# A change to a kernel

A Trainium2 kernel in raw Bass. Each change is traced through the code before it is run; then its result is given, and at the end why.

## The inputs

From the reference program:

~~~python
D_MODEL = 1024
BATCH = 1
SEQ = 128
DEPTH = 1
DEC_BATCH = 1
DEC_SEQ = 2048
PAST_LEN = 256
GRID_W = 64
MIX_WIDTH = D_MODEL
POOL_WINDOWS = (2, 4, 8, 16)
POOL_WIDTH = MIX_WIDTH // 4
POOL_GROUP = POOL_WIDTH // len(POOL_WINDOWS)
ATTN_WIDTH = MIX_WIDTH - POOL_WIDTH
N_HEADS = 6
HEAD_DIM = ATTN_WIDTH // (2 * N_HEADS)
V_DIM = 2 * HEAD_DIM
IN_WIDTH = POOL_WIDTH + 3 * ATTN_WIDTH
N_EXPERTS = 16
CAPACITY_FACTOR = 2
D_EXPERT = D_MODEL
ROPE_BASE = 10000.0
EPS = 1e-6
Q_BLOCK = 128
kernel_name = "hybrid_pool_diffattn_ec_moe_diffusion_step"
_drawn_inputs = setup_inputs
def setup_inputs(seed: int = 0) -> dict:
    key = jax.random.key(seed)
    ks = jax.random.split(key, 32)
    f32 = jnp.float32
    nrm = lambda k, shape, s: jax.random.normal(k, shape, f32) * s
    D = D_MODEL
    return {
        "x_prompt": nrm(ks[0], (BATCH, SEQ, D), 1.0),
        "x_sample": nrm(ks[1], (DEC_BATCH, DEC_SEQ, D), 1.0),
        "cache_k": nrm(ks[2], (DEC_BATCH, DEPTH, PAST_LEN, N_HEADS, 2, HEAD_DIM), 1.0),
        "cache_v": nrm(ks[3], (DEC_BATCH, DEPTH, PAST_LEN, N_HEADS, V_DIM), 1.0),
        "c": nrm(ks[4], (DEC_BATCH, D), 1.0),
        "c_ctx": nrm(ks[5], (D,), 1.0),
        "norm1_g": 1.0 + nrm(ks[6], (DEPTH, D), 0.02),
        "norm2_g": 1.0 + nrm(ks[7], (DEPTH, D), 0.02),
        "w_ada": nrm(ks[8], (DEPTH, D, 6 * D), 0.5 * D ** -0.5),
        "b_ada": nrm(ks[9], (DEPTH, 6 * D), 0.02),
        "w_in": nrm(ks[10], (DEPTH, D, IN_WIDTH), D ** -0.5),
        "q_norm_g": 1.0 + nrm(ks[11], (DEPTH, HEAD_DIM), 0.02),
        "k_norm_g": 1.0 + nrm(ks[12], (DEPTH, HEAD_DIM), 0.02),
        "lambda_q1": nrm(ks[13], (DEPTH, HEAD_DIM), 0.1),
        "lambda_k1": nrm(ks[14], (DEPTH, HEAD_DIM), 0.1),
        "lambda_q2": nrm(ks[15], (DEPTH, HEAD_DIM), 0.1),
        "lambda_k2": nrm(ks[16], (DEPTH, HEAD_DIM), 0.1),
        "subln_g": 1.0 + nrm(ks[17], (DEPTH, V_DIM), 0.02),
        "w_pool": nrm(ks[18], (DEPTH, len(POOL_WINDOWS), POOL_GROUP, POOL_GROUP), POOL_GROUP ** -0.5),
        "pool_scale": 1.0 + nrm(ks[19], (DEPTH, POOL_WIDTH), 0.1),
        "w_out": nrm(ks[20], (DEPTH, MIX_WIDTH, D), MIX_WIDTH ** -0.5),
        "w_router": nrm(ks[21], (DEPTH, D, N_EXPERTS), D ** -0.5),
        "w_gate": nrm(ks[22], (DEPTH, N_EXPERTS, D, D_EXPERT), D ** -0.5),
        "w_up": nrm(ks[23], (DEPTH, N_EXPERTS, D, D_EXPERT), D ** -0.5),
        "w_down": nrm(ks[24], (DEPTH, N_EXPERTS, D_EXPERT, D), D_EXPERT ** -0.5),
    }
def setup_inputs(seed=0):
    import zlib
    import numpy as np
    out = dict(_drawn_inputs(seed))
    spreads = {}
    factors = {'cache_k': 6.348,
     'cache_v': 5.296,
     'norm1_g': 2.875,
     'norm2_g': 8.0,
     'q_norm_g': 8.0,
     'k_norm_g': 3.16,
     'lambda_q1': 8.0,
     'lambda_k1': 8.0,
     'lambda_q2': 8.0,
     'lambda_k2': 8.0,
     'subln_g': 8.0,
     'pool_scale': 4.328}
    for name, (base, spread) in spreads.items():
        noise = np.random.default_rng([zlib.crc32(name.encode()), seed]).standard_normal(out[name].shape)
        drawn = base * np.exp(spread * noise) if base else spread * noise
        out[name] = __import__('jax').numpy.asarray(drawn.astype(out[name].dtype))
    for name, factor in factors.items():
        out[name] = (out[name] * factor).astype(out[name].dtype)
    return out
~~~

## The kernel

This version passes the check below. Parts that the changes do not touch are left out, as marked.

~~~python
from contextlib import ExitStack
import numpy as np
import concourse.bass as bass
from concourse import mybir
F32 = mybir.dt.float32
F32R = mybir.dt.float32r
BF16 = mybir.dt.bfloat16
U32 = mybir.dt.uint32
ALU = mybir.AluOpType
ACT = mybir.ActivationFunctionType
AX = mybir.AxisListType.X
P = 128
D = 1024
KD = D // P
T = 2048
TP = 128
NS = T // P
NT = NS + 1
# ... lines 19 to 28 left out
NE = 16
CAP = 2 * T // NE
CAPP = 2 * TP // NE
SLOTS = CAPP + CAP
PAD = 8
MODS = 6 * D
# ... lines 35 to 47 left out
        self.h, self.j, self.odd, self.first = h, j, odd, first
# ... lines 49 to 73 left out
class Event:
    def __init__(self, sem, per, par=None, sync=None):
        self.sem, self.par, self.sync = sem, par, sync
# ... lines 77 to 84 left out
    def before(self, s):
        if s.j is None:
            return self.start[(s.h, s.i)]
        base = self.start[(s.h, s.first + s.odd)]
        pair = self.per[(s.h, s.first)] + self.per[(s.h, s.first + 1)]
        return base + pair * s.j if pair else base
    def wait(self, eng, s, k=0):
# ... lines 92 to 101 left out
PIECE = KD * 3 * P // PIECES
# ... lines 103 to 107 left out
        for odd in range(2):
# ... lines 109 to 111 left out
def stage_heads(nc, g, io, outs, held):
# ... lines 113 to 115 left out
    TGROUPS = [[0, 1]] + [list(range(b, b + 4)) for b in range(2, BLOCKS, 4)]
# ... lines 117 to 119 left out
    with ExitStack() as ctx:
        def sb(name, shape, dt=F32):
            return ctx.enter_context(nc.sbuf_tensor(name, shape, dt))
        def lent(name, width):
            with nc.sbuf_tensor(name, [P, width], F32) as x:
                return x[:]
        def sem(name):
            sems.append(held.enter_context(nc.semaphore(name)))
            return sems[-1]
# ... lines 129 to 227 left out
        qT_dram = nc.dram_tensor("qT_d", (2, NS, P, 2 * P), F32).ap()
# ... lines 229 to 282 left out
        w_in, w_hi, w_lo = sem("w_in_h"), sem("w_hi"), sem("w_lo")
# ... lines 284 to 317 left out
        def _(sp):
# ... lines 319 to 321 left out
            def load_queries(t, prior):
                if t.front == "sample":
# ... lines 324 to 330 left out
                    turned = qT_dram[(t.h - 1) % 2, bass.ds(t.i, 1)].rearrange("o p c -> (o p) c")
                    sp.dma_start(qT[:, t.par, 0:2 * P].bitcast(F32), turned).then_inc(qT_in[t.par].sem, 16)
                    for a in range(2):
                        sp.dma_start(qT[HD * a:HD * a + HD, t.par, 2 * P:4 * P].bitcast(F32),
                                     turned[HD - HD * a:P - HD * a]).then_inc(qT_in[t.par].sem, 16)
# ... lines 336 to 349 left out
            def load_weights(h, parts=range(3)):
                if h:
                    sp.wait_ge(w_hi, PIECES * h)
# ... lines 353 to 469 left out
            def load_first_halves(s):
# ... lines 471 to 473 left out
                bias = io["b_ada"][0, 2 * D:MODS].rearrange("(i j c) -> j i c", j=4, c=64)
                for j in range(4):
                    for b in range(2):
                        dst = bias2[32 * j + b:32 * j + b + 1].rearrange("p (i c) -> p i c", c=64)
                        sp.dma_start(dst, bias[j:j + 1]).then_inc(mod2_in, 16)
# ... lines 479 to 543 left out
        def _(pe):
# ... lines 545 to 610 left out
            def weighted(s, n):
# ... lines 612 to 619 left out
                for m, b in enumerate(blocks):
                    vals = v[:, head % 2, b, :] if s.back == "sample" else vp[:, head % 2, :]
# ... lines 622 to 633 left out
            def project(s, ks):
                if ks[0] == 0:
# ... lines 636 to 640 left out
                    if s.zero:
                        pe.wait_ge(w_hi, PIECES * (s.h + 1))
# ... lines 643 to 862 left out
        def _(act):
            def copy_turned(s, n):
# ... lines 865 to 870 left out
                nc.scalar.copy(aT[:, n % 2, 0:w_], ps_t[:, n % 2, 0:w_]).then_inc(aT_act.sem, 1)
            def exps(s, c, some=slice(None)):
# ... lines 873 to 875 left out
                for n, (lo, hi) in list(enumerate(groups_of(s)))[some]:
# ... lines 877 to 882 left out
                    nc.scalar.activation(out, src, ACT.Exp, bias=negm[:, s.par, c:c + 1], scale=HD ** -0.5,
                                         accum_out=acc).then_inc(exp_done.sem, 1)
            def squares_kq(s):
                qk_copied.wait(act, s)
                ms_done.wait(act, s)
                for j in range(4):
                    nc.scalar.activation(qk2[:, j, :], qk[:, j, :], ACT.Square,
                                         accum_out=sq4[:, j:j + 1]).then_inc(sq_done.sem, 1)
                sq_done.wait(act, s, 4)
                r4_done.wait(act, s)
                nc.scalar.activation(ms4[:], sq4[:], ACT.Copy, bias=EPS, scale=1.0 / HD).then_inc(ms_done.sem, 1)
            def keep_half(s):
                ada2_done.wait(act, s, 1)
                nc.scalar.copy(mod2[:, bass.ds(64 * s.i, 64)], ps_m[:, 0:64]).then_inc(mod2_done.sem, 1)
            def square_out(s):
                o_done.wait(act, s, 1)
                oms_done.wait(act, s)
                nc.scalar.activation(o_sq[:], o[:], ACT.Square, accum_out=oss[:]).then_inc(o_sq_done.sem, 1)
            def split_kq(s):
                rot_done.wait(act, s, 1)
                kq_ready.wait(act, s)
                nc.scalar.copy(parts[:, :, 0, :].bitcast(F32R), rot[:]).then_inc(hi_done.sem, 1)
            def split_past(s):
# ... lines 906 to 908 left out
                nc.scalar.copy(past_parts[:, :, :, 0, :].bitcast(F32R), past[:]).then_inc(past_hi, 1)
# ... lines 910 to 915 left out
            def copy_projected(s):
# ... lines 917 to 919 left out
                nc.scalar.copy(qk[:].rearrange("p j d -> p (j d)"), projected(s)[:, 0:2 * P]).then_inc(qk_copied.sem, 1)
# ... lines 921 to 927 left out
                nc.scalar.copy(dst, projected(s)[:, 2 * P:3 * P]).then_inc(v_copied.sem, 1)
            def split_piece(s):
                act.wait_ge(w_in, 48 * (s.h + 2))
                qkv_ready.wait(act, Slot(s.h, 1))
                nc.scalar.copy(flat(w[:, (s.h + 1) % 2, 0])[:, bass.ds(PIECE * piece_of(s), PIECE)],
                               w_raw[:].rearrange("p k c n -> p (k c n)")[:, bass.ds(PIECE * piece_of(s), PIECE)]
                               ).then_inc(w_hi, 1)
            def square_rows(t):
# ... lines 936 to 938 left out
                nc.scalar.activation(junk[t >= 3], xt[:, t % 4, :], ACT.Square, accum_out=ss[:, t:t + 1]).then_inc(ss_done, 1)
            def copy_spread(j):
                act.wait_ge(rows_ready, 2 - j)
                for half in range(2):
                    src = (ps_s[:, half * 512:half * 512 + 512], ps_t[:, half, :])[j]
                    nc.scalar.copy(rows_s[:, j, half * 512:half * 512 + 512], src).then_inc(rows_copied, 1)
            def copy_prompt(n):
                j, half = 1 - n // 2, n % 2
                act.wait_ge(rows_p_ready, n + 1)
                nc.scalar.copy(rows_p[:, j, half * 512:half * 512 + 512], ps_m[:]).then_inc(rows_p_copied, 1)
# ... lines 949 to 957 left out
            def copy_pool(t):
# ... lines 959 to 961 left out
                nc.scalar.copy(p_tok[:, t % 2, :], ps_s[:, 2048:2048 + POOL]).then_inc(p_copied, 1)
            def high_pooled(n):
# ... lines 964 to 967 left out
                nc.scalar.activation(cat_of(n)[:, :, 0, :].bitcast(F32R), mixed_at(n).rearrange("p (t c) -> p t c", c=P),
                                     ACT.Copy, scale=pscale[:, n % 2:n % 2 + 1]).then_inc(catp_hi, 1)
            def copy_kq(s):
                kq_ready.wait(act, s, 1)
                qT_saved[s.par].wait(act, s)
                nc.scalar.copy(qT_out[:, s.par, :], ps_t[:, 1, 0:2 * P]).then_inc(kq_copied.sem, 1)
                nc.scalar.copy(kT[:, 0, :, PAST + P * (s.i - 1):PAST + P * s.i],
                               ps_t[:, 1, 2 * P:4 * P].rearrange("p (c n) -> p c n", c=2)).then_inc(kq_copied.sem, 1)
            def copy_pT(s):
# ... lines 977 to 980 left out
                nc.scalar.copy(dst, ps_t[:, 0, 2 * P:4 * P].rearrange("p (f n) -> p f n", f=2)).then_inc(pT_copied, 1)
# ... lines 982 to 985 left out
            def split_rest(h):
                act.wait_ge(w_in, 48 * (h + 1))
                for n in range(PIECES):
                    sl = slice(PIECE * n, PIECE * n + PIECE)
                    nc.scalar.copy(flat(w[:, h % 2, 0])[:, sl], w_raw[:].rearrange("p k c n -> p (k c n)")[:, sl]).then_inc(w_hi, 1)
# ... lines 991 to 1030 left out
            def body(s):
# ... lines 1032 to 1058 left out
                if s.h == H - 1 and s.j is None and s.i == NS - 1:
                    act.wait_ge(blk_zero, 5)
                    nc.scalar.copy(scT_wide[:, :, 0:2], scT[:]).then_inc(c_silu, 1)
# ... lines 1062 to 1076 left out
            nc.scalar.copy(wp[:, 0], wp_raw).then_inc(wp_hi, 1)
# ... lines 1078 to 1091 left out
        def _(pool):
# ... lines 1093 to 1096 left out
            def rotate(s):
# ... lines 1098 to 1105 left out
                nc.gpsimd.tensor_tensor(cosp[:], qkn[:], t[:, 0], ALU.mult).then_inc(cos_done.sem, 1)
                def halves(x, b):
                    return x.rearrange("p j (a b c) -> p (j a) b c", a=2, b=2)[:, :, b, :]
                for b in range(2):
                    nc.gpsimd.tensor_tensor(halves(sinp[:], b), halves(qkn[:], 1 - b), halves(t[:, 1], b),
                                            ALU.mult).then_inc(sin_done.sem, 1)
# ... lines 1112 to 1117 left out
                nc.gpsimd.tensor_tensor(rot[:], cosp[:], sinp[:], ALU.add).then_inc(rot_done.sem, 1)
# ... lines 1119 to 1153 left out
            nc.gpsimd.affine_select(out=g.ident[:], in_=g.ident[:], compare_op=ALU.not_equal, fill=1.0, base=0,
                                    pattern=[[-1, P]], channel_multiplier=1).then_inc(g.consts, 1)
# ... lines 1156 to 1162 left out
            nc.gpsimd.memset(pT[:, :, PAD + T:LP], 0.0).then_inc(pads_zero, 1)
# ... lines 1164 to 1170 left out
        def _(dve):
            def coefficient(s):
# ... lines 1173 to 1175 left out
                nc.vector.tensor_reduce(l[:], sums, AX, ALU.add).then_inc(l_sum.sem, 1)
# ... lines 1177 to 1180 left out
                nc.vector.scalar_tensor_tensor(coef[:], l[:, 0:1], rl[:, 1:2], neglam[:], ALU.mult,
                                               ALU.mult).then_inc(coef_done.sem, 1)
                coef_done.wait(dve, s, 1)
            def mix(s, n):
                if s.back == "sample":
                    lo, hi = TGROUPS[n][0] * P, (TGROUPS[n][-1] + 1) * P
# ... lines 1187 to 1189 left out
                nc.vector.scalar_tensor_tensor(a, b, coef[:], a, ALU.mult, ALU.add).then_inc(mixed.sem, 1)
            def maximum(s, c, n):
                lo, hi = groups_of(s)[n]
# ... lines 1193 to 1195 left out
                nc.vector.tensor_reduce(mx[:, c, n:n + 1], ps_s[:, at:at + hi - lo], AX, ALU.max).then_inc(mx_part.sem, 1)
            def negate(s, c):
# ... lines 1198 to 1202 left out
                nc.vector.tensor_scalar(negm[:, s.par, c:c + 1], mxc[:, c:c + 1], -HD ** -0.5, None,
                                        ALU.mult).then_inc(negm_done.sem, 1)
            def normal_kq(s):
# ... lines 1206 to 1208 left out
                nc.vector.tensor_tensor(qkn[:], qk[:], r4[:].rearrange("p (j o) -> p j o", o=1).broadcast_to([P, 4, HD]),
                                        ALU.mult).then_inc(qkn_done.sem, 1)
# ... lines 1211 to 1230 left out
            def split_piece(s):
                dve.wait_ge(w_hi, PIECES * (s.h + 1) + piece_of(s) + 1)
                sl = bass.ds(PIECE * piece_of(s), PIECE)
                nc.vector.tensor_tensor(flat(w[:, (s.h + 1) % 2, 1])[:, sl],
                                        w_raw[:].rearrange("p k c n -> p (k c n)")[:, sl],
                                        flat(w[:, (s.h + 1) % 2, 0])[:, sl].bitcast(F32), ALU.subtract).then_inc(w_lo, 1)
            def evacuate(s):
# ... lines 1238 to 1240 left out
                nc.vector.tensor_scalar(o[:], ps_m[:, 0:P], rl[:, 0:1], None, ALU.mult).then_inc(o_done.sem, 1)
            def mean_square(s):
                o_sq_done.wait(dve, s, 1)
                orr_done.wait(dve, s)
                nc.vector.tensor_scalar(oms[:], oss[:], 1.0 / P, EPS, ALU.mult, ALU.add).then_inc(oms_done.sem, 1)
            def normal_out(s):
                orr_done.wait(dve, s, 1)
                oT_ready.wait(dve, s)
                nc.vector.tensor_scalar(on[:], o[:], orr[:], None, ALU.mult).then_inc(on_done.sem, 1)
            def split_out(s):
                oT_ready.wait(dve, s, 1)
                cat_saved[s.par].wait(dve, s, 0)
                turned = out_at(s)
                nc.vector.tensor_scalar(cat[:, s.par, 0, :], turned, sg[:], None, ALU.mult).then_inc(o_hi.sem, 1)
# ... lines 1255 to 1258 left out
            def mod_rows(n):
# ... lines 1260 to 1264 left out
                nc.vector.tensor_tensor(mod[:, 512 * n:512 * n + 512], ps_s[:, 512 * n:512 * n + 512],
                                        mod[:, 512 * n:512 * n + 512], ALU.add).then_inc(mod_done, 1)
            def means(t):
                dve.wait_ge(ss_done, t + 1)
                nc.vector.tensor_scalar(ms[:, t:t + 1], ss[:, t:t + 1], 1.0 / D, EPS, ALU.mult, ALU.add).then_inc(msx_done, 1)
            def scale_rows(t):
# ... lines 1271 to 1276 left out
                nc.vector.scalar_tensor_tensor(xt[:, t % 4, :], xt[:, t % 4, :], rinv[:, t:t + 1], rows[:, 0, :], ALU.mult,
                                               ALU.mult).then_inc(xs_done, 1)
                dve.wait_ge(xs_done, 2 * t + 1)
                nc.vector.tensor_tensor(xt[:, t % 4, :], xt[:, t % 4, :], rows[:, 1, :], ALU.add).then_inc(xs_done, 1)
# ... lines 1281 to 1286 left out
            def make_tab(s):
# ... lines 1288 to 1295 left out
                for n in range(2):
                    ins = nc.vector.tensor_tensor(
# ... lines 1298 to 1302 left out
            def linked(ins):
                made[0] += 1
                ins.then_inc(chain, 1)
            def settled():
                dve.wait_ge(chain, made[0])
            def pool_sums(n):
# ... lines 1309 to 1329 left out
                for side, at, wanted in ((0, PAD, t0 in (0, NS)), (1, size, t0 in (NS - 2, NS))):
                    for r, x in ((0, one), (64, two)):
                        if wanted:
                            linked(nc.vector.tensor_tensor(x[r:r + 64, at:at + PAD], x[r:r + 64, at:at + PAD],
                                                           edge[r:r + 64, fc, side, :], ALU.mult))
                settled()
                if 2 <= n < LATE:
                    dve.wait_ge(mix_ready, n - 1)
                for r, x in ((0, one), (64, two)):
                    nc.vector.scalar_tensor_tensor(pooled_of(n)[r:r + 64, :], x[r:r + 64, PAD:PAD + size],
                                                   inv_w[r:r + 64, fc:fc + 1], src[r:r + 64, PAD:PAD + size],
                                                   ALU.mult, ALU.subtract).then_inc(pooled_done, 1)
                dve.wait_ge(pooled_done, 2 * (n + 1))
            def low_pooled(n):
                dve.wait_ge(catp_hi, n + 1)
                nc.vector.scalar_tensor_tensor(cat_of(n)[:, :, 1, :].bitcast(F32R),
                                               mixed_at(n).rearrange("p (t c) -> p t c", c=P),
                                               pscale[:, n % 2:n % 2 + 1], cat_of(n)[:, :, 0, :], ALU.mult,
                                               ALU.subtract).then_inc(catp_lo, 1)
            def split_rest(h):
                for n in range(PIECES):
                    sl = slice(PIECE * n, PIECE * n + PIECE)
                    dve.wait_ge(w_hi, PIECES * h + n + 1)
                    nc.vector.tensor_tensor(flat(w[:, h % 2, 1])[:, sl], w_raw[:].rearrange("p k c n -> p (k c n)")[:, sl],
                                            flat(w[:, h % 2, 0])[:, sl].bitcast(F32), ALU.subtract).then_inc(w_lo, 1)
# ... lines 1355 to 1375 left out
            def add_bias(s):
                dve.wait_ge(mod2_in, 16 * 8)
                mod2_done.wait(dve, s)
                nc.vector.tensor_tensor(mod2, mod2, bias2, ALU.add).then_inc(mod2_done.sem, 1)
# ... lines 1380 to 1476 left out
            nc.vector.tensor_reduce(quarter, g.ident[:].rearrange("p (j c) -> p c j", j=4), AX, ALU.add).then_inc(picked, 1)
            dve.wait_ge(picked, 1)
            for b in range(2):
                nc.vector.tensor_copy(picker[:, b, :], quarter[:, b:b + 1].broadcast_to([P, P])).then_inc(picked, 1)
            dve.wait_ge(b_in, 16)
            nc.vector.tensor_scalar(mod[0:2, D:2 * D], mod[0:2, D:2 * D], 1.0, None, ALU.add).then_inc(picked, 1)
            for n in range(4):
                mod_rows(n)
                if n >= 2:
                    half = slice(512 * n - D, 512 * n - D + 512)
                    dve.wait_ge(g1_in, 16)
                    dve.wait_ge(mod_done, n + 1)
                    nc.vector.tensor_tensor(g1row[:, half], mod[:, 512 * n:512 * n + 512], g1row[:, half],
                                            ALU.mult).then_inc(a_row, 1)
# ... lines 1491 to 1501 left out
            nc.vector.tensor_tensor(lam_prod, pairs[:, :, 0, :], pairs[:, :, 1, :], ALU.mult).then_inc(lam_step, 1)
            dve.wait_ge(lam_step, 1)
            nc.vector.tensor_reduce(lam2[:], lam_prod, AX, ALU.add).then_inc(lam_step, 1)
# ... lines 1505 to 1507 left out
            nc.vector.tensor_scalar(neglam[:], neglam[:], -LAMBDA_INIT, None, ALU.add).then_inc(lam_step, 1)
            nc.vector.tensor_scalar(sg[:], sg_raw[:], 1.0 - LAMBDA_INIT, None, ALU.mult).then_inc(lam_step, 1)
# ... lines 1510 to 1519 left out
def stage_output(nc, g, io, outs, held):
    LOOP_FROM, LOOP_PAIRS = 3, 6
    sems = []
    with ExitStack() as ctx:
        def sb(name, shape, dt=F32):
            return ctx.enter_context(nc.sbuf_tensor(name, shape, dt))
        def sem(name):
            sems.append(held.enter_context(nc.semaphore(name)))
            return sems[-1]
# ... lines 1529 to 1561 left out
        def run_tiles(eng, body):
            for t in range(LOOP_FROM):
                body(t, t % 2, 0, t // 2)
            with eng.Fori(0, LOOP_PAIRS) as j:
                for odd in range(2):
                    t = LOOP_FROM + 2 * j + odd
                    body(t, (LOOP_FROM + odd) % 2, 0, j + (LOOP_FROM + odd) // 2)
# ... lines 1569 to 1668 left out
        def _(dve):
# ... lines 1670 to 1673 left out
            def make_rows(b):
                dve.wait_ge(gate_in if b else rows_in, 16 * 4)
                nc.vector.scalar_tensor_tensor(rows[:, b, 2, :], rows[:, b, 2, :], 1.0, g2[:], ALU.add,
                                               ALU.mult).then_inc(rows_made, 1)
                dve.wait_ge(rows_made, b + 1)
            def softmax(t):
# ... lines 1680 to 1683 left out
                nc.vector.tensor_scalar(nmax[:], lmax[:], -1.0, None, ALU.mult).then_inc(nmax_done, 1)
# ... lines 1685 to 1688 left out
                nc.vector.tensor_scalar(dst, lexp[:], lrec[:], None, ALU.mult).then_inc(aff_done, 1)
            def body(t, par, prompt, before):
# ... lines 1691 to 1696 left out
                for half in range(2):
                    sl = slice(512 * half, 512 * half + 512)
                    nc.vector.tensor_tensor(x1[:, par, sl], ps_y[:, par, half, :], rows[:, prompt, 0, sl],
                                            ALU.mult).then_inc(gated, 1)
                wait_positive(dve, x_in[par], 16 * before + 16)
                wait_positive(dve, gated, 2 * t + 2)
                nc.vector.tensor_tensor(x1[:, par, :], x1[:, par, :], xt[:, par, :], ALU.add).then_inc(x1_done, 1)
# ... lines 1704 to 1708 left out
                nc.vector.tensor_scalar(ms[:, par:par + 1], ss[:, par:par + 1], 1.0 / D, EPS, ALU.mult,
                                        ALU.add).then_inc(ms_done, 1)
# ... lines 1711 to 1713 left out
                nc.vector.scalar_tensor_tensor(h2[:, par, :], x1[:, par, :], rinv[:, par:par + 1],
                                               rows[:, prompt, 2, :], ALU.mult, ALU.mult).then_inc(scaled, 1)
                wait_positive(dve, scaled, t + 1)
                nc.vector.tensor_tensor(h2[:, par, :], h2[:, par, :], rows[:, prompt, 1, :], ALU.add).then_inc(h2_done, 1)
# ... lines 1718 to 1720 left out
        def _(act):
            for k in range(KD):
                act.wait_ge(wraw_in[k], 16)
                nc.scalar.copy(w[:, 0, k, :], w_raw[:, k, :]).then_inc(whi, 1)
            def exponentials(t):
                wait_positive(act, nmax_done, t + 1)
                wait_positive(act, aff_done, t)
                nc.scalar.activation(lexp[:], ps_l[:, 0:NE], ACT.Exp, bias=nmax[:], accum_out=lsum[:]).then_inc(lexp_done, 1)
            def copies(t):
                wait_positive(act, logits_ready, t)
                for half in range(2):
                    wait_positive(act, h2T_ready, 2 * t + half + 1)
                    nc.scalar.copy(h2T[:, 4 * half:4 * half + 4, :],
                                   ps_t[:, half, :].rearrange("p (k c) -> p k c", c=P)).then_inc(h2T_done, 1)
            def body(t, par, prompt, before):
# ... lines 1736 to 1741 left out
                nc.scalar.activation(junk[:], x1[:, par, :], ACT.Square, accum_out=ss[:, par:par + 1]).then_inc(ss_done, 1)
# ... lines 1743 to 1748 left out
                wait_positive(pool, ms_done, t + 1)
                wait_positive(pool, scaled, t - 1)
                nc.gpsimd.tensor_tensor(rinv[:, par:par + 1], ms[:, par:par + 1], g.nhalf[:, 0:1],
                                        ALU.pow).then_inc(rinv_done, 1)
            clear_spent(pool, spent)
            run_tiles(pool, body)
RAW, RING, EARLY = 4, 3, 3
def open_weights(nc, g, ctx):
    g.raw = ctx.enter_context(nc.sbuf_tensor("e_raw", [P, RAW, 2048], F32))
    g.ew = ctx.enter_context(nc.sbuf_tensor("e_w", [P, RING, 2, 2048], F32R))
    g.h2p = ctx.enter_context(nc.sbuf_tensor("h2_prompt", [P, D], F32))
    g.gate2 = ctx.enter_context(nc.sbuf_tensor("gate2", [P, 2, D], F32))
    g.raw_in = [ctx.enter_context(nc.semaphore(f"raw_in{q}")) for q in range(RAW)]
    g.w_hi, g.w_lo, g.h2p_in, g.gate2_in = (
        ctx.enter_context(nc.semaphore(n)) for n in ("e_whi", "e_wlo", "h2p_in", "gate2_in"))
def slab_source(io, e, s):
    name, q = ("w_down", s - 8) if s >= 8 else ("w_gate" if s % 2 == 0 else "w_up", s // 2)
# ... lines 1766 to 1772 stand in the diff
            return ctx.enter_context(nc.sbuf_tensor(name, shape, dt))
        def sem(name):
            sems.append(held.enter_context(nc.semaphore(name)))
            return sems[-1]
        ones = sb("ones", [P, 2, P], BF16)
# ... lines 1778 to 1784 stand in the diff
        same = sb("same", [P, P], BF16)
        lane = sb("lane", [P, P], U32)
        lane2 = sb("lane2", [P, P], U32)
        offset = sb("offset", [P, 2], U32)
        cand = sb("cand", [P, 2], U32)
        bound = sb("bound", [P, 2], U32)
        digit = sb("digit", [P, 2], U32)
        mask = sb("mask", [P, NT, NE], BF16)
        above = sb("above", [P, NT, NE])
        equal = sb("equal", [P, NT, NE], BF16)
        room = sb("room", [P, 2, NE])
        pick = sb("pick", [P, NT, NE])
        sel = sb("sel", [P, NT, NE], BF16)
        rest = sb("rest", [P, NT, NE])
        ps_c = ctx.enter_context(nc.psum_tensor("ps_c", [P, 512], F32))
        ps_r = ctx.enter_context(nc.psum_tensor("ps_r", [P, NS, NE], F32))
        pad_r = ctx.enter_context(nc.psum_tensor("pad_r", [P, 256], F32))
        ps_rp = ctx.enter_context(nc.psum_tensor("ps_rp", [P, 512], F32))
        ps_w = ctx.enter_context(nc.psum_tensor("ps_w", [P, 4, 512], F32))
# ... lines 1804 to 1809 stand in the diff
        block = ctx.enter_context(nc.Block())
        @block.sync
        def _(sp):
            for s in range(RAW):
                sp.dma_start(g.raw[:, s, :].rearrange("p (k n) -> p k n", n=256), slab_source(io, 0, s)
                             ).then_inc(g.raw_in[s], 16)
            sp.dma_start(g.h2p[:], g.h2[NS * P:NT * P, :]).then_inc(g.h2p_in, 16)
            sp.dma_start(g.gate2[:, 0, :], g.mod[0, 5 * D:6 * D].partition_broadcast(P)).then_inc(g.gate2_in, 16)
            sp.dma_start(g.gate2[:, 1, :], g.mod[1, 5 * D:6 * D].partition_broadcast(P)).then_inc(g.gate2_in, 16)
        def over_tiles(x, n):
            return x.rearrange("p (o e) -> p o e", o=1).broadcast_to([P, n, NE])
        @block.vector
        def _(dve):
            made = [0]
            def linked(ins):
                made[0] += 1
                ins.then_inc(step, 1)
            def settled():
                dve.wait_ge(step, made[0])
            linked(nc.vector.memset(caps[:, 0:1], float(CAP)))
            linked(nc.vector.memset(caps[:, 1:2], float(CAPP)))
            linked(nc.vector.memset(cand[:], 0))
            for n in range(2):
                rows = slice(8 * n, 8 * n + 8 + n)
                src = g.aff[:, rows, :].rearrange("p t (o e) -> p t o e", o=1)
                nc.vector.tensor_copy(wide[:, rows], src.broadcast_to([P, 8 + n, STEPS, NE])).then_inc(spread, 1)
            dve.wait_ge(made_lanes, 2)
            linked(nc.vector.tensor_scalar(lane2[:], lane[:], NE - 1, None, ALU.bitwise_and))
            linked(nc.vector.tensor_scalar(offset[:, 1:2], offset[:, 0:1], 4, 3 * (ROUNDS - 1), ALU.logical_shift_right,
# ... lines 1839 to 1870 stand in the diff
            settled()
            linked(nc.vector.tensor_copy(wide[:, 0, :, :].rearrange("p k e -> p (k e)").bitcast(U32), cand[:, 0:1].broadcast_to([P, P])))
            linked(nc.vector.tensor_copy(wide[:, 1, :, :].rearrange("p k e -> p (k e)").bitcast(U32), cand[:, 1:2].broadcast_to([P, P])))
            wide_done = made[0]
            dve.wait_ge(th_ready, 1)
            for n, rows in enumerate((slice(0, NS), slice(NS, NT))):
                th = over_tiles(ps_c[:, P * n + P:P * n + P + NE], rows.stop - rows.start)
                linked(nc.vector.tensor_tensor(mask[:, rows, :], g.aff[:, rows, :], th, ALU.is_gt))
                linked(nc.vector.tensor_tensor(equal[:, rows, :], g.aff[:, rows, :], th, ALU.is_equal))
            settled()
            masks_done = made[0]
            linked(nc.vector.tensor_copy(above[:], mask[:]))
            dve.wait_ge(counted, 1)
            linked(nc.vector.tensor_scalar(room[:].rearrange("p b e -> p (b e)"), ps_c[:, 0:2 * NE], -1.0, float(CAP),
                                           ALU.mult, ALU.add))
            settled()
            dve.wait_ge(ranks, 1)
            linked(nc.vector.tensor_tensor(pick[:, 0:NS, :], ps_r[:], over_tiles(room[:, 0, :], NS), ALU.is_lt))
            linked(nc.vector.tensor_tensor(pick[:, NS, :], ps_rp[:, 0:NE], room[:, 1, :], ALU.is_lt))
            settled()
            linked(nc.vector.tensor_tensor(pick[:], pick[:], equal[:], ALU.mult))
            settled()
            linked(nc.vector.tensor_tensor(sel[:], pick[:], above[:], ALU.add))
            sel_done = made[0]
            settled()
            linked(nc.vector.tensor_copy(g.vals[:, :, :, 2], g.aff[:]))
            settled()
            linked(nc.vector.tensor_tensor(rest[:], g.aff[:], g.vals[:, :, :, 2], ALU.subtract))
            settled()
            linked(nc.vector.tensor_copy(g.vals[:, :, :, 3], rest[:]))
            settled()
            linked(nc.vector.tensor_tensor(g.vals[:, :, :, 4], rest[:], g.vals[:, :, :, 3], ALU.subtract))
            dve.wait_ge(ranks, 2)
            linked(nc.vector.scalar_tensor_tensor(g.place[:, 0:NS, :], ps_r[:], 1.0, sel[:, 0:NS, :], ALU.add, ALU.mult))
            linked(nc.vector.scalar_tensor_tensor(g.place[:, NS, :], ps_rp[:, 0:NE], 1.0, sel[:, NS, :], ALU.add,
                                                  ALU.mult))
            settled()
            g.sel_steps = (wide_done, masks_done, sel_done)
        @block.gpsimd
        def _(pool):
            nc.gpsimd.iota(lane[:], [[1, P]], base=P, channel_multiplier=-1).then_inc(made_lanes, 1)
            nc.gpsimd.iota(offset[:, 0:1], [[0, 1]], base=0, channel_multiplier=1).then_inc(made_lanes, 1)
            for n, value in enumerate((1.0, float(RATIO))):
                nc.gpsimd.memset(ones[:, n, :], value).then_inc(set_up, 1)
            pool.wait_ge(set_up, 2)
# ... lines 1916 to 1930 stand in the diff
                for n in range(4):
                    if n % 2 == 0:
                        pool.wait_ge(step, g.round_steps[2 * s + n // 2])
                    sl = slice(512 * n, 512 * n + 512)
                    nc.gpsimd.tensor_tensor(g.ew[:, s, 1, sl], g.raw[:, s, sl], g.ew[:, s, 0, sl].bitcast(F32),
# ... lines 1936 to 1950 stand in the diff
            def count():
                for t in range(NS):
                    nc.tensor.matmul(ps_c[:, 0:NE], ones[:, 0, :], mask[:, t, :], start=(t == 0), stop=(t == NS - 1))
                return nc.tensor.matmul(ps_c[:, NE:2 * NE], ones[:, 1, :], mask[:, NS, :], start=True, stop=True)
            def turn(n):
                pe.wait_ge(spread, n // 2 + 1 if n < 4 else 2)
                for t in range(4 * n, min(4 * n + 4, NT)):
                    at = (t % 4) * P
                    mm = nc.tensor.transpose(ps_w[:, n, at:at + P] if n < 4 else ps_rp[:, 0:P],
                                             wide[:, t].rearrange("p k e -> p (k e)"), g.ident[:])
                mm.then_inc(turned, 1)
            def rank(m, unit):
                nc.tensor.matmul(ps_r[:], tri[:, 0, :], m[:, 0:NS, :], start=True, stop=False, skip_group_check=True)
                for t in range(NS - 1):
                    later = m[:, t:t + 1, :].broadcast_to([P, NS - 1 - t, NE])
                    nc.tensor.matmul(ps_r[:, t + 1:NS, :], ones[:, 0, :], later, start=False, stop=(t == NS - 2),
                                     skip_group_check=True)
# ... lines 1968 to 1971 left out
            for r in range(ROUNDS):
# ... lines 1973 to 1984 left out
def stage_experts(nc, g, io, outs):
# ... lines 1986 to 1988 left out
    with ExitStack() as ctx:
        def sb(name, shape, dt=F32):
            return ctx.enter_context(nc.sbuf_tensor(name, shape, dt))
        def sem(name):
            sems.append(ctx.enter_context(nc.semaphore(name)))
            return sems[-1]
        raw, w, h2p, gate2 = g.raw, g.ew, g.h2p, g.gate2
        hot = sb("hot", [P, NS, CAP], BF16)
# ... lines 1997 to 2003 left out
        i_next = sb("i_next", [P, 3], U32)
        i_cur = sb("i_cur", [P, 3], U32)
# ... lines 2006 to 2017 left out
        raw_in, w_hi, w_lo, h2p_in, gate2_in = g.raw_in, g.w_hi, g.w_lo, g.h2p_in, g.gate2_in
        sems.extend(raw_in + [w_hi, w_lo, h2p_in, gate2_in])
# ... lines 2020 to 2046 left out
        def _(sp):
            def body(e, before, more):
                for s in range(0 if before else RAW, SLABS):
# ... lines 2050 to 2055 left out
                    sp.dma_start(raw[:, s % RAW, :].rearrange("p (k n) -> p k n", n=256), slab_source(io, e, s)
                                 ).then_inc(raw_in[s % RAW], 16)
            run_experts(sp, body)
        @block.gpsimd
        def _(pool):
# ... lines 2061 to 2071 left out
            def scatter(e, more):
# ... lines 2073 to 2078 left out
                for n in range(3):
# ... lines 2080 to 2083 left out
                    nc.gpsimd.indirect_dma_start(dst, bass.IndirectOffsetOnAxis(i_cur[0:rows, n:n + 1], 0),
                                                 y[0:rows, n, :], None, compute_op=ALU.add).then_inc(added, 16)
# ... lines 2086 to 2095 left out
        def _(pe):
# ... lines 2097 to 2125 left out
            def turn_back(e, d):
# ... lines 2127 to 2129 left out
                for f in range(2):
                    at = ((2 * d + f) % 4) * P
                    for m, (c0, wd) in enumerate(TILES):
# ... lines 2133 to 2203 left out
        def _(act):
            def split(e, s, more):
                if isinstance(e, int) and e == 0 and s < EARLY:
# ... lines 2207 to 2211 left out
                wait_positive(act, raw_in[s % RAW], 16 * (3 * e + s // RAW + 1))
                wait_read(act, e, s - RING)
                nc.scalar.copy(w[:, s % RING, 0, :], raw[:, s % RAW, :]).then_inc(w_hi, 1)
            def picked(p):
                act.wait_ge(xTp_ready, p + 1)
                nc.scalar.copy(xTp[:, :, 0, 2 * p:2 * p + 2, :].rearrange("p e k c -> p k e c"), picked_at(p)
                               ).then_inc(xTp_hi, 1)
            def place_prompt(e):
# ... lines 2220 to 2223 left out
                nc.scalar.copy(xT[:, :, :, 0:CAPP], src).then_inc(xT_placed, 1)
            def turned(e, p):
                wait_positive(act, xT_ready, PAIRS * e + p + 1)
                nc.scalar.copy(xT[:, 0, 2 * p:2 * p + 2, CAPP:], turned_at(e, p)).then_inc(xT_hi, 1)
            def body(e, before, more):
                for s in range(SLABS):
                    split(e, s + 2, more)
                    if s < 8:
# ... lines 2232 to 2236 left out
                        else:
                            wait_positive(act, h32_done, 4 * e + q + 1)
                            nc.scalar.copy(hid[:, 0, 2 * q:2 * q + 2, :], h32[:]).then_inc(hid_hi, 1)
                    else:
                        d = s - 8
                        wait_positive(act, yT_turned, 4 * e + d - 1)
                        for f in range(2):
                            wait_positive(act, yT_ready, 8 * e + 2 * d + f + 1)
                            nc.scalar.copy(yT[:, d % 2, f, :], ps_gu[:, 2 * (d % 2) + f, 0:SLOTS]).then_inc(yT_copied, 1)
                            if more and f == 0:
                                turned(e + 1, d)
# ... lines 2248 to 2252 left out
            for p in range(PAIRS):
                turned(0, p)
            run_experts(act, body)
        @block.vector
        def _(dve):
            def one_hot(e):
                wait_positive(dve, listed, e)
                at = g.place[:, :, bass.ds(e, 1)]
                nc.vector.tensor_tensor(hot[:], g.slots[:].rearrange("p (o c) -> p o c", o=1).broadcast_to([P, NS, CAP]),
                                        at[:, 0:NS].broadcast_to([P, NS, CAP]), ALU.is_equal).then_inc(hot_done, 1)
                nc.vector.tensor_tensor(hot_p[:], g.slots[:, 0:CAPP],
                                        at[:, NS].broadcast_to([P, CAPP]), ALU.is_equal).then_inc(hot_done, 1)
                nc.vector.tensor_copy(vcur[:], g.vals[:, :, bass.ds(e, 1), :].rearrange("p t o c -> p t (o c)")
                                      ).then_inc(hot_done, 1)
            def first_hot():
                for t in range(NS):
                    ins = nc.vector.tensor_scalar(hot[:, t, :], g.slots[:], place_0[:, t:t + 1], None, ALU.is_equal)
                ins.then_inc(hot_done, 1)
                nc.vector.tensor_tensor(hot_p[:], g.slots[:, 0:CAPP], g.place[:, NS, 0:1].broadcast_to([P, CAPP]),
                                        ALU.is_equal).then_inc(hot_done, 1)
            def read_list(e):
# ... lines 2274 to 2280 left out
                nc.vector.scalar_tensor_tensor(i_next[:], found[:, :, 1], float(P), found[:, :, 0], ALU.mult,
                                               ALU.add).then_inc(idx_done, 1)
                nc.vector.tensor_tensor(gsum[:], found[:, :, 3], found[:, :, 4], ALU.add).then_inc(gs1, 1)
                wait_positive(dve, gs1, e + 1)
                nc.vector.tensor_tensor(g_next[:], found[:, :, 2], gsum[:], ALU.add).then_inc(gs2, 1)
            def move_list(e):
# ... lines 2287 to 2289 left out
                nc.vector.tensor_tensor(i_cur[:], i_next[:], g.tile_off[:], ALU.subtract).then_inc(moved, 1)
                nc.vector.tensor_copy(g_cur[:], g_next[:]).then_inc(moved, 1)
            def split(e, s, more):
                if isinstance(e, int) and e == 0 and s < EARLY:
# ... lines 2294 to 2298 left out
                wait_positive(dve, w_hi, SLABS * e + s + 1)
                nc.vector.tensor_tensor(w[:, s % RING, 1, :], raw[:, s % RAW, :], w[:, s % RING, 0, :].bitcast(F32),
                                        ALU.subtract).then_inc(w_lo, 1)
            def picked(p):
                dve.wait_ge(xTp_hi, p + 1)
                hi, lo = (xTp[:, :, a, 2 * p:2 * p + 2, :].rearrange("p e k c -> p k e c") for a in range(2))
                nc.vector.tensor_tensor(lo, picked_at(p), hi.bitcast(F32), ALU.subtract).then_inc(xTp_lo, 1)
            def turned(e, p):
                wait_positive(dve, xT_hi, PAIRS * e + p + 1)
                hi, lo = (xT[:, a, 2 * p:2 * p + 2, CAPP:] for a in range(2))
                nc.vector.tensor_tensor(lo, turned_at(e, p), hi.bitcast(F32), ALU.subtract).then_inc(xT_lo, 1)
# ... lines 2310 to 2313 left out
            def result(e, half):
                wait_positive(dve, yT_turned, 4 * e + 2 * half + 2)
                wait_positive(dve, moved, 2 * e + 2)
                for m in range(3):
                    rows = CAPP if m == 0 else P
                    sl = slice(512 * half, 512 * half + 512)
                    nc.vector.scalar_tensor_tensor(y[0:rows, m, sl], ps_d[0:rows, m, :], g_cur[0:rows, m:m + 1],
                                                   gate2[0:rows, int(m == 0), sl], ALU.mult, ALU.mult).then_inc(y_done, 1)
            def body(e, before, more):
                for s in range(SLABS):
# ... lines 2324 to 2332 left out
                    if s < 8 and s % 2 == 1:
# ... lines 2334 to 2337 left out
                        nc.vector.tensor_tensor(h32[:], sg_[:], ps_gu[:, 2:4, 0:SLOTS], ALU.mult).then_inc(h32_done, 1)
# ... lines 2339 to 2341 left out
                    if s >= 8 and more:
                        turned(e + 1, s - 8)
                if not more:
                    result(e, 1)
            nc.vector.memset(found[:], float(NS)).then_inc(found_set, 1)
            nc.vector.tensor_copy(place_0[:], g.place[:, 0:NS, 0]).then_inc(found_set, 1)
            nc.vector.tensor_copy(vcur[:], g.vals[:, :, 0, :]).then_inc(hot_done, 1)
            dve.wait_ge(found_set, 2)
            first_hot()
            nc.vector.tensor_tensor(hot_all[:], g.slots[:, 0:CAPP].rearrange("p (o c) -> p o c", o=1).broadcast_to(
                [P, NE, CAPP]), g.place[:, NS, :].rearrange("p (e o) -> p e o", o=1).broadcast_to([P, NE, CAPP]),
# ... lines 2353 to 2356 left out
            for p in range(PAIRS):
                turned(0, p)
            dve.wait_ge(gate2_in, 32)
            run_experts(dve, body)
def build(nc, io, outs, stop=None):
# ... lines 2362 to 2367 left out
    with ExitStack() as ctx:
        def sb(name, shape, dt=F32):
            return ctx.enter_context(nc.sbuf_tensor(name, shape, dt))
# ... lines 2371 to 2380 left out
        g.slots = sb("slots", [P, CAP], BF16)
        g.vals = sb("vals", [P, NT, NE, 5], BF16)
        g.tile_off = sb("tile_off", [P, 3])
# ... lines 2384 to 2418 left out
def kernel(**inputs):
# ... lines 2420 to 2425 left out
    io = {name: nc.dram_tensor(name, a.shape, F32, kind="ExternalInput").ap() for name, a in arrays.items()}
# ... lines 2427 to 2430 left out
~~~

## The check

Each version is built for the chip and then run in the instruction-level simulator with its race detector on. The run must end, and the outputs must be finite and agree with the reference within bounds. A version can fail by a data race, a semaphore race, a deadlock, NaN or inf, wrong values, a read of memory that it has not written, or a refusal by the build. The simulator fills memory that was never written with NaN and refuses most reads of bytes that still belong to an earlier tile. The race detector takes semaphore waits and drains, with what follows from them, as order. Queue order serves between TensorE's matmuls and transposes, except in the row-tile case below; on another engine it does not order a compute instruction's write after an earlier compute instruction's read, whatever the distance. It also counts as data races, when nothing orders them, two engines on one PSUM bank and 32-partition quadrant, reads included; two matmuls from different row tiles of one tiling mode into one bank and quadrant; and two Pool instructions in which different Q7 cores both read or both write the same 16 partitions, the cores being counted from each operand's start partition. A wait on an engine's compute instruction covers its earlier compute instructions. Most reads of SBUF or PSUM bytes last written under another tensor's name are refused, padding included.

## Change 1, to the kernel above

~~~diff
--- before.py
+++ after.py
@@ -1766,7 +1766,7 @@
     src = io[name][0].rearrange("e (k p) n -> e p k n", p=P)
     return src[bass.ds(e, 1), :, :, 256 * q:256 * q + 256].rearrange("o p k n -> (o p) k n")
 def stage_select(nc, g, io, held):
-    ROUNDS, STEPS = 10, 8
+    ROUNDS, STEPS, SIGNED, LIFT = 10, 8, 1024, 2.0 ** 100
     sems = []
     with ExitStack() as ctx:
         def sb(name, shape, dt=F32):
@@ -1778,7 +1778,11 @@
         tri = sb("tri", [P, 2, P], BF16)
         wide = sb("wide", [P, NT, STEPS, NE])
         affT = sb("affT", [P, NT * P])
+        odd = sb("odd", [P, SIGNED])
         passing = sb("passing", [P, T], BF16)
+        signs = sb("signs", [P, SIGNED], BF16)
+        sign_sum = sb("sign_sum", [P, 1])
+        lifted = sb("lifted", [P, 1])
         count_s = sb("count_s", [P, 2])
         caps = sb("caps", [P, 2])
         ind = sb("ind", [P, 2], BF16)
@@ -1804,6 +1808,8 @@
         set_up, tri_made = sem("set_up"), sem("tri_made")
         spread, turned, turned_s, turned_p, made_lanes = (sem(n) for n in ("spread", "sel_turned", "sel_act", "sel_dve", "made_lanes"))
         tried, judged, found_digit, th_ready, counted = (sem(n) for n in ("tried", "judged", "found_digit", "th_ready", "counted"))
+        odd_made, bound_made, lift_done, tallied, halved = (
+            sem(n) for n in ("odd_made", "bound_made", "lift_done", "tallied", "halved"))
         step, ranks, iotas, low_part = sem("sel_step"), sem("ranks"), sem("iotas"), sem("low_part")
         RATIO = CAP // CAPP
         spent, g.spent = g.spent, sems
@@ -1839,32 +1845,48 @@
                                            ALU.logical_shift_left))
             settled()
             linked(nc.vector.tensor_scalar(same[:], lane2[:], 0.0, None, ALU.is_equal))
-            linked(nc.vector.tensor_copy(bound[:], offset[:, 1:2].broadcast_to([P, 2])))
+            nc.vector.tensor_copy(bound[:], offset[:, 1:2].broadcast_to([P, 2])).then_inc(bound_made, 1)
+            dve.wait_ge(bound_made, 1)
             settled()
             linked(nc.vector.memset(same[0:NE, :], 0.0))
-            for n in (1, 3):
-                dve.wait_ge(turned, n + 1)
-                nc.vector.tensor_copy(affT[:, 512 * n:512 * n + 512], ps_w[:, n, :]).then_inc(turned_p, 1)
-            dve.wait_ge(turned_p, 2)
-            dve.wait_ge(turned_s, 3)
+            for n in range(2):
+                dve.wait_ge(turned_s, n + 1)
+                nc.vector.tensor_scalar(odd[:, 512 * n:512 * n + 512].bitcast(U32), affT[:, 512 * n:512 * n + 512].bitcast(U32),
+                                        1, None, ALU.bitwise_or).then_inc(odd_made, 1)
+            dve.wait_ge(turned, 4)
+            nc.vector.tensor_copy(affT[:, 512 * 3:512 * 4], ps_w[:, 3, :]).then_inc(turned_p, 1)
+            dve.wait_ge(turned_p, 1)
+            dve.wait_ge(turned_s, 4)
             round_steps = []
             for r in range(ROUNDS):
                 shift = 3 * (ROUNDS - 1 - r)
+                shared = r + 1 < ROUNDS
                 settled()
-                for n, (lo, hi) in enumerate(((0, T), (T, NT * P))):
+                for n, (lo, hi) in enumerate(((SIGNED if shared else 0, T), (T, NT * P))):
                     linked(nc.vector.tensor_scalar(passing[:, 0:hi - lo], affT[:, lo:hi], bound[:, n:n + 1].bitcast(F32), None,
                                                    ALU.is_ge, ALU.add, accum_out=count_s[:, n:n + 1]))
                     settled()
+                if shared:
+                    dve.wait_ge(tallied, r + 1)
+                    linked(nc.vector.tensor_scalar(caps[:, 0:1], sign_sum[:], 0.5, float(CAP - SIGNED // 2), ALU.mult, ALU.add))
+                    settled()
                 nc.vector.tensor_tensor(ind[:], count_s[:], caps[:], ALU.is_ge).then_inc(tried, 1)
-                if r + 1 < ROUNDS:
+                if shared:
                     linked(nc.vector.tensor_scalar(offset[:, 1:2], offset[:, 1:2], 3, None, ALU.logical_shift_right))
+                if r:
+                    linked(nc.vector.tensor_tensor(cand[:], digit[:], cand[:], ALU.bitwise_or))
                 dve.wait_ge(judged, r + 1)
+                if r + 2 == ROUNDS:
+                    linked(nc.vector.memset(caps[:, 0:1], float(CAP)))
+                settled()
                 linked(nc.vector.tensor_scalar(digit[:], ps_c[:, 0:2], float(1 << shift), None, ALU.mult))
                 settled()
-                if r + 1 < ROUNDS:
-                    linked(nc.vector.scalar_tensor_tensor(bound[:], digit[:], offset[:, 1:2], cand[:], ALU.bitwise_or,
-                                                          ALU.bitwise_or))
-                linked(nc.vector.tensor_tensor(cand[:], digit[:], cand[:], ALU.bitwise_or))
+                if shared:
+                    nc.vector.scalar_tensor_tensor(bound[:], digit[:], offset[:, 1:2], cand[:], ALU.bitwise_or,
+                                                   ALU.bitwise_or).then_inc(bound_made, 1)
+                    dve.wait_ge(bound_made, r + 2)
+                else:
+                    linked(nc.vector.tensor_tensor(cand[:], digit[:], cand[:], ALU.bitwise_or))
                 if r >= 1:
                     round_steps.append(made[0])
             g.round_steps = round_steps
@@ -1916,15 +1938,6 @@
             for n in range(2):
                 nc.gpsimd.affine_select(out=tri[:, n, :], in_=ones[:, n, :], compare_op=ALU.is_gt, fill=0.0, base=0,
                                         pattern=[[1, P]], channel_multiplier=-1).then_inc(tri_made, 1)
-            nc.gpsimd.iota(g.slots[:], [[1, CAP]], base=1, channel_multiplier=0,
-                           allow_small_or_imprecise_dtypes=True).then_inc(iotas, 1)
-            nc.gpsimd.iota(g.vals[:, :, :, 0], [[0, NT], [0, NE]], base=0, channel_multiplier=1,
-                           allow_small_or_imprecise_dtypes=True).then_inc(iotas, 1)
-            nc.gpsimd.iota(g.vals[:, :, :, 1], [[1, NT], [0, NE]], base=0, channel_multiplier=0,
-                           allow_small_or_imprecise_dtypes=True).then_inc(iotas, 1)
-            nc.gpsimd.memset(g.tile_off[:], 0.0).then_inc(iotas, 1)
-            pool.wait_ge(iotas, 4)
-            nc.gpsimd.memset(g.tile_off[:, 0:1], float(T)).then_inc(iotas, 1)
             clear_spent(pool, spent)
             for s in range(EARLY):
                 pool.wait_ge(g.w_hi, s + 1)
@@ -1936,15 +1949,36 @@
                                             ALU.subtract).then_inc(low_part, 1)
                 pool.wait_ge(low_part, 4 * s + 4)
                 pool.sem_inc(g.w_lo, 1)
+            nc.gpsimd.iota(g.slots[:], [[1, CAP]], base=1, channel_multiplier=0,
+                           allow_small_or_imprecise_dtypes=True).then_inc(iotas, 1)
+            nc.gpsimd.iota(g.vals[:, :, :, 0], [[0, NT], [0, NE]], base=0, channel_multiplier=1,
+                           allow_small_or_imprecise_dtypes=True).then_inc(iotas, 1)
+            nc.gpsimd.iota(g.vals[:, :, :, 1], [[1, NT], [0, NE]], base=0, channel_multiplier=0,
+                           allow_small_or_imprecise_dtypes=True).then_inc(iotas, 1)
+            nc.gpsimd.memset(g.tile_off[:], 0.0).then_inc(iotas, 1)
+            pool.wait_ge(iotas, 4)
+            nc.gpsimd.memset(g.tile_off[:, 0:1], float(T)).then_inc(iotas, 1)
         @block.scalar
         def _(act):
-            for n in (0, 2, 4):
+            for n in (0, 1, 2, 4):
                 act.wait_ge(turned, n + 1)
                 src = ps_w[:, n, :] if n < 4 else ps_rp[:, 0:P]
                 nc.scalar.copy(affT[:, 512 * n:min(512 * n + 512, NT * P)], src).then_inc(turned_s, 1)
-            for s in range(EARLY):
-                act.wait_ge(g.raw_in[s], 16)
-                nc.scalar.copy(g.ew[:, s, 0, :], g.raw[:, s, :]).then_inc(g.w_hi, 1)
+            for r in range(ROUNDS - 1):
+                act.wait_ge(bound_made, r + 1)
+                nc.scalar.activation(lifted[:], bound[:, 0:1].bitcast(F32), ACT.Copy, scale=LIFT).then_inc(lift_done, 1)
+                if r == 0:
+                    act.wait_ge(odd_made, 2)
+                act.wait_ge(lift_done, r + 1)
+                nc.scalar.activation(signs[:], odd[:], ACT.Sign, bias=lifted[:], scale=-LIFT,
+                                     accum_out=sign_sum[:]).then_inc(tallied, 1)
+                s, second = divmod(r, 2)
+                if s < EARLY:
+                    act.wait_ge(g.raw_in[s], 16)
+                    if second:
+                        act.wait_ge(halved, s + 1)
+                    sl = slice(1024 * second, 1024 * second + 1024)
+                    nc.scalar.copy(g.ew[:, s, 0, sl], g.raw[:, s, sl]).then_inc(g.w_hi if second else halved, 1)
         @block.tensor
         def _(pe):
             wide_done, masks_done, sel_done = g.sel_steps
~~~

### Trace

1. The diff, in order.
 - New constants: SIGNED = 1024, LIFT = 2^100.
 - New SBUF: `odd` [128,1024] F32, `signs` bf16, `sign_sum`, `lifted`. Growth is about 6 KiB per partition.
 - New semaphores: odd_made, bound_made, lift_done, tallied, halved.
 - Vector engine: `bound` moves from `step` to bound_made. `odd` is made from affT columns 0 to 1023. Only chunk 3 of ps_w is copied there. The round loop counts 1024 to 2047 itself, and `caps[:, 0:1]` is rewritten from `sign_sum`. `cand` is updated one round late.
 - Pool: the iotas and the tile_off memsets move after the EARLY loop.
 - Scalar engine: it copies chunks 0, 1, 2 and 4, then per round does a lift, a Sign with accumulation and half a slab split.

2. Does the Sign tally give the right count? The instruction forms -LIFT·odd + lifted, where lifted = LIFT·bound. Shared rounds have shift = 27 down to 3, so `bound` has its low three bits zero. `odd` has bit 0 set, so the two are never equal and Sign is never 0. For nonnegative floats, aff >= bound holds exactly when (aff|1) > bound. The sum is therefore 1024 - 2c, where c is the passing count. The test count_s + c >= 256 becomes count_s >= 256 - 512 + 0.5·sum. The code has `sign_sum[:], 0.5, float(CAP - SIGNED // 2)`, which is 0.5·sum - 256. They agree.

3. Range. Ten 3-bit digits keep bound below 0x40000000, which is under 2.0, so lifted is below 2^101 with no overflow. Scaling by a power of two is exact, and it lifts a lowest subnormal to 2^-49. The difference keeps its sign. The Trainium skill gives ACTIVATE as func(scale·in + bias) with a [128,1] bias operand and an accumulator output, which these lines use. Copy with a scale and no bias also occurs in `high_pooled`.

4. Who fills affT and `odd`? turned_s counts chunks 0, 1, 2, 4 as 1, 2, 3, 4. `dve.wait_ge(turned_s, n + 1)` for n = 0, 1 covers exactly the columns that the OR reads. Chunk 3 is copied after turned >= 4, with turned_p waited at 1. turned_s >= 4 then covers 1024 to 1535 and the prompt columns 2048 to 2175. Each ps_w chunk is one 2 KiB bank with one reader, which waits for its turn. The last round reads columns 0 to 2047, all written by then. The scalar engine waits odd_made >= 2 before its first Sign.

5. `bound`, round 0: it is written with bound_made = 1, and the scalar engine waits 1. At the end of round r it is rewritten, but the vector engine has by then passed `tallied >= r + 1`. The Sign of that round follows `act.wait_ge(lift_done, r + 1)`, so the lift's read of bound is finished. The vector engine's own bound reads were settled. Round 4: wait 5, rewritten as increment 6. Round 8: rewritten as 10, after which the scalar loop (r up to 8, waits up to 9) is over. No overwrite precedes a read.

6. Could `lifted`, `signs` or `sign_sum` be overwritten early on the scalar engine, where queue order does not protect a read? The lift of round r + 1 needs bound_made >= r + 2. That is issued after tallied >= r + 1 (the Sign finished) and after `caps` was settled (sign_sum was read). All three are ordered.

7. `caps` is rewritten each shared round. The earlier reader is `ind`, whose tried leads through the tensor engine to judged, waited before the next round. At r = 8, `memset(caps[:, 0:1], float(CAP))` comes after judged >= 9 and is settled, so round 9 compares against 256 over the full 2048. `count_s` and `ind` have the same protection.

8. `cand` and `digit`. r = 0: digit_0 is made and bound = digit_0 | offset | 0. r = 1: cand = digit_0 | 0, settled before digit_1 overwrites digit. r = 8: cand holds digits 0 to 7, bound adds digit_8. r = 9: cand takes digit_8, then the else branch adds digit_9. The final value holds all ten. bound's reads of cand, digit and offset end at `dve.wait_ge(bound_made, r + 2)` before the next writes. offset's shift is settled before bound uses it.

9. Slab halves. r = 0 writes half 0 of slab 0 with halved 1. r = 1 waits halved >= 1 and writes half 1 with w_hi 1. r = 2, 3 and 4, 5 do slabs 1 and 2; r >= 6 does none. w_hi ends at 3 as before, and Pool's `wait_ge(g.w_hi, s + 1)` covers both halves, since halved was waited first.

10. Is there a cycle? Vector waits on tallied, scalar waits on bound_made, raw_in and its own counts, and Pool waits on w_hi and step. Nothing in the rounds waits on Pool. round_steps has nine entries (r = 1 to 9) and index 5 is the largest used. Each value is at most the current step count, so it is reached. The tensor engine's round lines are left out; turned_p now ends at 1 rather than 2, and only an unseen wait there could matter.

11. Pool's moved iotas. During this stage the vector engine writes vals components 2 to 4, while the iotas write components 0 and 1, so the bytes differ. The two tile_off memsets are separated by iotas >= 4. All operands start at partition 0, so the Q7 split is the same. Formerly the low_part waits followed these instructions on Pool. Now the last memset stands at the queue's end with no wait. Its readers, such as `move_list` with tile_off and `one_hot` with slots, are in the next stage, behind the end of `nc.Block()`. What the Block's end emits is not printed, and the Trainium skill does not say. If it does not drain Pool, this would be a race, and clearing iotas with it.

12. Operands: U32 bitwise OR on SBUF views, Sign from SBUF to bf16 and the F32 view of U32 bound are all legal on their engines. The selection buffers are small beside 208 KiB. Five further semaphores stay a small addition to an unseen count.

13. Weighing: the arithmetic agrees, and the round-carried buffers traced above are closed by tallied, bound_made, judged or `settled()`. The riskiest new access is the rewriting of `bound` while the scalar engine lifts it, closed by `dve.wait_ge(tallied, r + 1)`. The remaining doubt is the iotas at the end of Pool's queue, which rests on the stage boundary. A pass is the forecast.

Verdict before the run: it passes the check (chance of passing: 82 in 100).

### Result

The version passed the check. It also gave the right result on a Trainium2 chip.

## Why change 1 passed

A near version failed with a data race:

~~~text
PsumBankConflict: PSUM bank conflict (core 0): DVE READ(ps_w) and the earlier Activation READ(ps_w) both use PSUM bank 4, partitions 0-31, and nothing orders them: the earlier instruction is Activation instruction #2156 and engine DVE is only synchronized with Activation instructions through #2155.
Prior Instruction I-18225 : ACT TensorCopy wait:S[sel_turned]>=1 out=[dt.float32@affT_set:[[2176, 128], [1, 512]]] in=[dt.float32@ps_w_set:[[2048, 128], [1, 512]]]  update:S[sel_act]++1
[cut]
~~~

From that version to this one:

~~~diff
--- before.py
+++ after.py
@@ -1851,7 +1851,7 @@
             linked(nc.vector.memset(same[0:NE, :], 0.0))
             for n in range(2):
-                dve.wait_ge(turned, n + 1)
-                nc.vector.tensor_scalar(odd[:, 512 * n:512 * n + 512].bitcast(U32), ps_w[:, n, :].bitcast(U32), 1, None,
-                                        ALU.bitwise_or).then_inc(odd_made, 1)
+                dve.wait_ge(turned_s, n + 1)
+                nc.vector.tensor_scalar(odd[:, 512 * n:512 * n + 512].bitcast(U32), affT[:, 512 * n:512 * n + 512].bitcast(U32),
+                                        1, None, ALU.bitwise_or).then_inc(odd_made, 1)
             dve.wait_ge(turned, 4)
             nc.vector.tensor_copy(affT[:, 512 * 3:512 * 4], ps_w[:, 3, :]).then_inc(turned_p, 1)
~~~

The easiest place to break was the low half of the sample scores, which the scalar engine must copy from `ps_w` and the vector engine must turn into `odd`.

In the near version both engines read the PSUM chunk, each released by `turned`. The message shows this: "DVE READ(ps_w)" against an Activation copy that waits `S[sel_turned]>=1`, on bank 4, partitions 0-31. That wait value fits the scalar copy for n = 0. The vector instruction is not printed in full; it is likely the `odd` OR for n = 0, which waited `turned, n + 1`. Both could start after the same transpose. Vector was synchronised only through #2155, one short of #2156.

This version waits `dve.wait_ge(turned_s, n + 1)` and reads `affT[:, 512 * n:512 * n + 512]`. The scalar list `(0, 1, 2, 4)` makes `turned_s` 1 and 2 mean chunks 0 and 1. Chunk 3 is read by vector alone, and chunks 0, 1 and 2 by scalar alone, so no two engines read one bank here.

The deciding rule is in the check text: two engines on one PSUM bank and quadrant race, reads included. The Trainium skill's PSUM page agrees: ScalarE and VectorE reads of one bank and quadrant collided on 20 of 20 executes. No chip run of the near version is shown.

The trace in hindsight. The forecast was right. Step 4 decided it: `turned_s` covers the columns of the OR, and each `ps_w` chunk has one reader. Step 13 ranked the `bound` rewrite as riskiest instead; that access is closed as stated.

Step 1 is false in one phrase: "per round does a lift, a Sign with accumulation and half a slab split". The split runs in rounds 0 to 5 of the nine scalar rounds; step 9 has the right count.

Step 7 rested on left-out tensor lines between `tried` and `judged`, step 10 on left-out round lines, and step 11 on the unprinted end of the Block. The simulator pass settles for this build that no race was found there and no wait hung. The chip run separately gave the right result.

To carry over. When a change gives a second engine a use for data in PSUM, check that it does not read the bank and quadrant on the same producer semaphore as the first reader. A read of the first reader's SBUF copy, after that copy's own semaphore, avoids the collision.
